# A change to a kernel

A Trainium2 kernel in raw Bass. Each change is traced through the code before it is run; then its result is given, and at the end why.

## The inputs

From the reference program:

~~~python
D_MODEL = 1024
BATCH = 1
SEQ = 256
DEPTH = 2
GRID_W = 64
CTX_LEN = 256
N_SUB = 3
D_FF = 2816
NA_HEADS = 8
NA_HEAD_DIM = 64
NA_KH = 8
NA_KW = 16
ML_HEADS = 4
ML_HEAD_DIM = 128
ML_CHUNK = 128
ROPE_THETA = 10000.0
SG_CHUNK = 128
SG_WIDTH = 2048
SG_GROUPS = 8
NA_WIDTH = NA_HEADS * NA_HEAD_DIM
ML_WIDTH = ML_HEADS * ML_HEAD_DIM
MIX_WIDTH = NA_WIDTH + ML_WIDTH
N_GATES = 4 * ML_HEADS
P_EVEN = 3 * NA_WIDTH + 4 * ML_WIDTH + N_GATES
SPLITS = (NA_WIDTH, 2 * NA_WIDTH, 3 * NA_WIDTH, 3 * NA_WIDTH + ML_WIDTH, 3 * NA_WIDTH + 2 * ML_WIDTH,
          3 * NA_WIDTH + 3 * ML_WIDTH, 3 * NA_WIDTH + 4 * ML_WIDTH)
N_EVEN = (DEPTH + 1) // 2
N_ODD = DEPTH // 2
EPS = 1e-6
HEAD_DIM = 64
BLOCK = 128
A_HEADS = 8
A_KV_HEADS = 2
WINDOW = 128
B_HEADS = 8
FOX_BIAS_INIT = 3.0
C_HEADS = 8
IDX_HEADS = 4
IDX_DIM = 64
DSA_TOPK_MAX = 256
D_HEADS = 8
MLA_Q_RANK = 256
MLA_KV_RANK = 128
MLA_NOPE = 64
MLA_ROPE = 32
MLA_V = 64
N_EXPERTS = 16
N_GROUPS = 4
TOPK_GROUPS = 1
def setup_inputs(seed=0):
    out = dict(first_inputs(seed))
    for name, value in second_inputs(seed + 1).items():
        if name != "x":
            out[name + "_2"] = value
    return out
def setup_inputs(seed=0):
    import zlib
    import numpy as np
    out = dict(_drawn_inputs(seed))
    spreads = {}
    factors = {'na_rpb': 8.0,
     'ml_head_g': 4.599,
     'sg_ln_g': 4.643,
     'sg_ln_b': 8.0,
     'even_b_f_2': 64.0,
     'even_sinks_2': 5.742,
     'odd_q_norm_2': 8.0,
     'odd_kv_norm_2': 8.0}
    for name, (base, spread) in spreads.items():
        noise = np.random.default_rng([zlib.crc32(name.encode()), seed]).standard_normal(out[name].shape)
        drawn = base * np.exp(spread * noise) if base else spread * noise
        out[name] = jnp.asarray(drawn.astype(out[name].dtype))
    for name, factor in factors.items():
        out[name] = (out[name] * factor).astype(out[name].dtype)
    return out
~~~

## The kernel

This version passes the check below. Parts that the changes do not touch are left out, as marked.

~~~python
from contextlib import ExitStack, nullcontext
import numpy as np
import concourse.bass as bass
from concourse import mybir
F32 = mybir.dt.float32
F32R = mybir.dt.float32r
I32 = mybir.dt.int32
ALU = mybir.AluOpType
ACT = mybir.ActivationFunctionType
AX = mybir.AxisListType
P = 128
D = 1024
KC = 8
T = 256
# ... lines 15 to 22 left out
ALPHA = float(4 ** 0.25)
# ... lines 24 to 30 left out
    def mark(self, *key):
        self.at[key] = self.count
# ... lines 33 to 35 left out
    def then_inc(self, sem, n):
        return self
# ... lines 38 to 52 left out
    def wait_ge(self, signal, *key):
        n = signal.count if not key else signal.at.get(key, 0) if self.counting else signal.at[key]
        if self.heard.get(signal, 0) < n:
            self.heard[signal] = n
            self.e.wait_ge(signal.sem, n)
# ... lines 58 to 62 left out
        self.block, self.ready = 2 * KC, []
# ... lines 64 to 68 left out
        out, self.ready = self.ready, []
# ... lines 70 to 72 left out
def program(nc, dram):
# ... lines 74 to 76 left out
    def sb(where, name, shape, dt=F32):
        return where.enter_context(nc.sbuf_tensor(name, shape, dt))
    result = signal("s_result")
    act_out = signal("s_act_out")
    dve_out = signal("s_dve_out")
# ... lines 82 to 89 left out
    const_in = {}
    banks = [ctx.enter_context(nc.psum_tensor(f"bank{i}", [P, 512], F32)) for i in range(8)]
    bank_of = {}
# ... lines 93 to 95 left out
    X = sb(ctx, "X", [P, KC, 2 * T])
    hh = sb(ctx, "hh", [P, KC, 2 * T], F32R)
    hl = sb(ctx, "hl", [P, KC, 2 * T], F32R)
# ... lines 99 to 107 left out
    def const(where, name, shape, view=None):
        const_in[name] = signal("s_c_" + name, 16)
# ... lines 110 to 113 left out
    ident = const(ctx, "ident", [P, P])
# ... lines 115 to 134 left out
        a.E = sb(where, f"E_{name}", [P, 4, n])
        a.ET = sb(where, f"ET_{name}", [P, 3, n])
        a.st = sb(where, f"st_{name}", [P, 4, units])
# ... lines 138 to 141 left out
        Y = sb(mx, "Y", [P, 2, D])
        with ExitStack() as ph:
            tmpm = sb(ph, "tmpm", [P, 4, T])
        na = Room()
# ... lines 146 to 148 left out
            na.vt = sb(ph, "vt", [P, 4, 512])
            na.bias = sb(ph, "bias", [P, 2, 2, T])
# ... lines 151 to 195 left out
        sg.st = sb(ph, "sst", [P, 2, 8])
    ffn_room(4, 1, 1, T, [(1, 2)])
    ev = Room()
    with ExitStack() as mx:
        ev.Y = sb(mx, "Y2", [P, 2, D])
        ev.qa = sb(mx, "e_qa", [P, 4, T])
        ev.ka = sb(mx, "e_ka", [P, T])
        ev.vA = sb(mx, "e_va", [P, 2, P])
        ev.qb = sb(mx, "e_qb", [P, 4, T])
        ev.kb = sb(mx, "e_kb", [P, 4, T])
        ev.vB = sb(mx, "e_vb", [P, 2, 512])
        ev.swm = const(mx, "swdist", [P, 2, T])
        ev.cam = const(mx, "causal", [P, 2, T])
        ev.snk = const(mx, "sinks", [P, 8], dram["sinks"].partition_broadcast(P))
        ev.bf = const(mx, "bf", [8, 1])
        ev.s8 = const(mx, "sel8", [8, 8, P])
        ev.fr = sb(mx, "e_fr", [8, 3, T])
        ev.on8 = sb(mx, "e_on8", [8, T])
        ev.cc = sb(mx, "e_cc", [P, 2, 8])
        ev.a = attention_room(mx, "ev", T, 32)
# ... lines 216 to 244 left out
    od = Room()
    with ExitStack() as mx:
        od.Y = sb(mx, "Y3", [P, 2, D])
        od.qc = sb(mx, "o_qc", [P, 4, T])
        od.kc = sb(mx, "o_kc", [P, T])
        od.qi = sb(mx, "o_qi", [P, 2, T])
        od.ki = sb(mx, "o_ki", [P, T])
        od.vw = sb(mx, "o_vw", [P, 2, P])
        od.wi = sb(mx, "o_wi", [P, 2, 4])
        od.kf = sb(mx, "o_kf", [P, 8, T])
        od.vD = sb(mx, "o_vd", [P, 2, 512])
        od.kr = sb(mx, "o_kr", [P, T])
        od.cq = sb(mx, "o_cq", [P, 3, T])
        od.ch = sb(mx, "o_ch", [P, 3, T], F32R)
        od.cl = sb(mx, "o_cl", [P, 3, T], F32R)
        od.qng = const(mx, "oqn", [P, 3])
        od.dist = const(mx, "dist", [P, 2, T])
        od.cam = const(mx, "causal2", [P, 2, T], dram["causal"])
        od.ocs = const(mx, "ocs", [P, 2, T])
        od.osw = const(mx, "oswap", [P, P])
        od.sc = sb(mx, "o_sc", [P, 2, T])
        od.wk = sb(mx, "o_wk", [P, 2, T])
        od.rl = sb(mx, "o_rl", [P, 2, T])
        od.eq = sb(mx, "o_eq", [P, T])
        od.cu = sb(mx, "o_cu", [P, T])
        od.m8 = sb(mx, "o_m8", [P, 8])
        od.cn = sb(mx, "o_cn", [P, 2])
        od.on = sb(mx, "o_on", [P, T])
        od.dd = sb(mx, "o_dd", [P, 2, T])
        od.rt = sb(mx, "o_rt", [P, 2, T])
        od.a = attention_room(mx, "od", T, 32)
    od.qf = X[:, :, T:2 * T]
    od.lsq = sq[:].rearrange("p a (b t) -> p (a b) t", b=2)
    moe_room(1)
    order = []
# ... lines 280 to 290 stand in the diff
    def half_rows(h):
        return slice(64 * (h % 2), 64 * (h % 2) + 64)
    def mvec(row, term):
        return MV[:, row, KC * term:KC * term + KC]
    def h_of(nm, terms, k):
        return ("hl", nm, (terms - 1) * KC + k)
    def tensor_program(e):
# ... lines 298 to 304 stand in the diff
        def claim(b, key, by, *drained):
            if b in st.drain:
                w.wait_ge(*st.drain[b])
            st.drain[b] = (by, *drained)
            bank_of[key] = b
            return banks[b]
        def bank(key, by, *drained):
            while st.turn % 8 in st.kept:
                st.turn += 1
            st.turn += 1
            return claim((st.turn - 1) % 8, key, by, *drained)
# ... lines 316 to 328 left out
        def pad():
            n = -st.tile % TILES
            if n:
                order[-1].extend([None] * n)
                result.mark("slab", st.tile // TILES)
                st.tile += n
# ... lines 335 to 341 left out
        def wmm(name, out, xh, xl, first, last, *key):
            h, l, slab = tiles([name])
            mm(out, h, xh, first, False)
            mm(out, h, xl, False, False)
            ended(mm(out, l, xh, False, last), slab, last, key)
# ... lines 347 to 400 left out
        def ffn(u, nm):
# ... lines 402 to 423 left out
            result.mark("h read", u)
            for k in (KC - 3, KC - 2, KC - 1):
# ... lines 426 to 438 stand in the diff
                    w.wait_ge(act_out, "exp", name, v)
# ... lines 440 to 479 stand in the diff
                for k in range(nk):
                    w.wait_ge(dve_out, *h(k))
                    wmm((name, d, k), b[:, 0:T], *part(k), k == 0, k == nk - 1, name, d)
                if after is not None and d:
                    after(d - 1)
            result.mark("h read", name)
            if after is not None:
                after(KC - 1)
        def h_part(k):
# ... lines 489 to 492 left out
        def sum_of(i, k, *x):
            w.wait_ge(dve_out, *x)
            ins = mm(st.sums[:, 0:T], ones[:], X[:, k, 0:T], k == 0, k == KC - 1)
            if k == KC - 1:
                ins.then_inc(*result("sum", i))
# ... lines 498 to 500 left out
        def mixer0():
# ... lines 502 to 504 left out
            project("min", 4, 4, 2 * T, h, dve_out, "nak")
            project_tok("min", 8, 512, 4, h, act_out, "nav")
            def logits(u, kd, qb, hd, b):
# ... lines 508 to 514 stand in the diff
            project("min", 4, 12, T, h, dve_out, "mq")
            project("min", 4, 16, 2 * T, h, dve_out, "mk")
# ... lines 517 to 575 left out
            for i in range(len(outs) + 2):
                if i < len(outs):
# ... lines 578 to 584 stand in the diff
                w.wait_ge(dve_out, "y gated", hd)
                turn_out("mix0", Y, 4 + hd)
# ... lines 587 to 590 left out
        def gating_mixer():
# ... lines 592 to 613 left out
            out_proj("sgout", lambda k: (zh[k // 8][:, k % 8, :], zl[k // 8][:, k % 8, :]), 16, lambda k: ("z", k))
            result.mark("sg phase")
# ... lines 616 to 656 stand in the diff
                for hd in range(4):
                    r = half_rows(hd)
# ... lines 659 to 664 left out
        def pump(n):
            for _ in range(n):
                next(st.selection, None)
        def odd_mixer():
# ... lines 669 to 721 left out
            def logits(u, kd, qb, hd, b):
                n = P * (qb + 1)
                if kd == "la":
                    w.wait_ge(dve_out, "okf")
                    return mm(b[:, 0:n], od.qf[0:96, hd, P * qb:P * qb + P], od.kf[0:96, hd, 0:n], True, True)
                if hd == 0 and qb == 0:
                    pump(100)
                r = half_rows(hd)
# ... lines 730 to 738 stand in the diff
            sums_begin(2)
            out_proj("wo1", h_part, KC, lambda k: ("turn l", "od", k), lambda d: sum_of(2, d, "wo1", d))
        def moe(l):
# ... lines 742 to 782 left out
            def group(g, n):
                S = n // P
# ... lines 785 to 886 left out
        st.host = True
        ffn(1, 0)
        st.host = False
# ... lines 890 to 913 left out
        assert st.tile % TILES == 0, st.tile
# ... lines 915 to 921 stand in the diff
                w.wait_ge(raw_in[i % NR], "slab", i)
                if i >= NB:
                    w.wait_ge(result, "slab", i - NB)
                e.activation(wh[i % NB][:], raw[i % NR][:], ACT.Copy).then_inc(*slab_high(i))
                st.split += 1
        def taken(n):
            for i in range(-(-st.tile // TILES), -(-(st.tile + n) // TILES)):
                split_upto(i + NB)
            st.tile += n
        def pad():
            st.tile += -st.tile % TILES
        def act(*a, key, **kw):
            w.wait_ge(act_out)
            e.activation(*a, **kw).then_inc(*act_out(*key))
# ... lines 936 to 959 left out
        def norm(nm, terms, tmp, *h_free):
            if h_free:
                w.wait_ge(result, "h read", *h_free)
            for u in range(KC * len(terms)):
                wi, k = divmod(u, KC)
                row, shift, _ = terms[wi]
# ... lines 966 to 968 left out
                e.activation(hh[:, k, T * wi:T * wi + T], tmp[:, u % 4, :], ACT.Identity,
                             bias=mvec(row, shift)[:, k:k + 1]).then_inc(*act_out("hh", nm, u))
        def ffn(u, nm):
            f = ffns[u]
            n = f.n
            for half, nf in enumerate(f.parts):
                f0 = sum(f.parts[:half])
                for i in range(f0, f0 + nf):
# ... lines 977 to 984 left out
                    e.activation(f.H[:, i - f0, :], f.f[:, i % 2, :], ACT.Copy).then_inc(*act_out("H", u, i))
# ... lines 986 to 989 left out
                    taken(nf)
# ... lines 991 to 1006 stand in the diff
                    w.wait_ge(result, "turned", name, v)
# ... lines 1008 to 1020 stand in the diff
            e.activation(hh[:, c, 0:T], banks[bank_of["turn", name, c]][:, 0:T], ACT.Copy).then_inc(*act_out("turn h", name, c))
        def mixer0():
            taken(4 * KC)
            taken(4 * KC)
            taken(4 * KC)
# ... lines 1026 to 1032 stand in the diff
            w.wait_ge(const_in["gateb"], 0)
            w.wait_ge(dve_out, "mixer0 phase 1")
# ... lines 1035 to 1046 left out
            for step in range(4):
                for d in range(2):
                    ch = seqs[d][step]
                    c = slice(P * ch, P * ch + P)
                    m0 = ml.mr[:, d, step:step + 1]
# ... lines 1052 to 1118 left out
        def gating_mixer():
# ... lines 1120 to 1127 left out
            def layer_norms():
                w.wait_ge(dve_out, "v mean")
                for q in range(2):
                    for half in range(2):
                        act(sq[:].rearrange("p a b -> p (a b)"), sg.v[:, q, D * half:D * half + D], ACT.Square,
                            bias=sg.st[:, q, 7:8], accum_out=sg.st[:, q, half:half + 1], key=("v square", q, half))
# ... lines 1134 to 1155 left out
        def scaled_parts(nm, bias, parts, h_free=()):
# ... lines 1157 to 1170 left out
        def even_mixer():
            taken(KC)
            w.wait_ge(result, "fg", 0)
            w.wait_ge(const_in["bf"], 0)
            w.wait_ge(dve_out, "ffn 4")
            w.wait_ge(result, "ffn 4")
            act(ev.fr[:, 0, :], banks[bank_of["fg", 0]][0:8, 0:T], ACT.Identity, bias=ev.bf[:], key=("fg", 0))
# ... lines 1178 to 1201 stand in the diff
                for h in range(4):
                    i = 4 * qb + h
# ... lines 1204 to 1210 left out
        def pump(n):
            for _ in range(n):
                next(st.selection, None)
        def odd_mixer():
# ... lines 1215 to 1240 left out
            for h in range(8):
                taken(2)
                w.wait_ge(result, "uq", h)
                e.activation(od.qf[:, h, :], banks[bank_of["uq", h]][:, 0:T], ACT.Copy,
                             scale=float(96.0 ** -0.5)).then_inc(*act_out("uq", h))
                pump(1)
            for h in range(8):
                taken(1)
                w.wait_ge(result, "ukvk", h)
                e.activation(od.kf[:, h, :], banks[bank_of["ukvk", h]][:, 0:T], ACT.Copy).then_inc(*act_out("ukvk", h))
                pump(1)
            taken(4)
            w.wait_ge(result, "ovd")
# ... lines 1254 to 1260 stand in the diff
            taken(8 * KC)
        def moe(l, *before):
# ... lines 1263 to 1272 left out
            def group(g, n):
                S = n // P
                blocks = [(s_, s_ == S - 1, slice(P * s_, P * s_ + P)) for s_ in range(S)]
# ... lines 1276 to 1364 left out
        moe(1, "odd phase")
        layer_norm(3, False)
# ... lines 1367 to 1373 stand in the diff
                i = st.split
                w.wait_ge(slab_high, i)
                e.tensor_tensor(wl[i % NB][:], raw[i % NR][:], wh[i % NB][:].bitcast(F32), ALU.subtract).then_inc(*slab_low(i))
                st.split += 1
        def taken(n):
            for i in range(-(-st.tile // TILES), -(-(st.tile + n) // TILES)):
                if st.host and i:
                    mod_sums()
                    for n_ in mods.advance(4):
                        mod_block(n_)
                split_upto(i + NB)
            st.tile += n
        def pad():
            st.tile += -st.tile % TILES
        def behind():
            w.wait_ge(dve_out)
# ... lines 1390 to 1444 left out
        def norm(nm, g, terms, n, tmp):
# ... lines 1446 to 1452 left out
            for u in range(U + 1):
# ... lines 1454 to 1464 left out
                if u:
                    wi, k = divmod(u - 1, KC)
                    c = slice(T * wi, T * wi + T)
                    row, shift, _ = terms[wi]
# ... lines 1469 to 1471 left out
        def ffn(u):
            f = ffns[u]
            n = f.n
            for half, nf in enumerate(f.parts):
# ... lines 1476 to 1493 left out
                for d in range(KC):
# ... lines 1495 to 1500 left out
                    for wi in range(len(f.terms)):
                        c = slice(T * wi, T * wi + T)
# ... lines 1503 to 1513 stand in the diff
                    behind()
                    e.tensor_reduce(mx, b[:, 0:n], AX.X, ALU.max).then_inc(*dve_out("mx", name, u))
                    behind()
                    if kd == "sw":
                        w.wait_ge(const_in["sinks"], 0)
# ... lines 1519 to 1526 stand in the diff
                    if kd == "sw":
                        e.tensor_tensor(rc, nm, ev.snk[:], ALU.add).then_inc(*dve_out("sink", v))
                        w.wait_ge(act_out, "sink", v)
                        e.tensor_tensor(sm, sm, rc, ALU.add).then_inc(*dve_out("sum", name, v))
                        behind()
# ... lines 1532 to 1554 stand in the diff
            for m in range(4):
                w.wait_ge(result, "naq", m)
                behind()
                e.tensor_scalar(na.qT[:, m, :], banks[bank_of["naq", m]][:, 0:T], 0.125, None, ALU.mult).then_inc(*dve_out("naq", m))
# ... lines 1559 to 1564 left out
            def bias_sum(u):
# ... lines 1566 to 1569 left out
                e.tensor_tensor(na.bias[:, 1, u % 2, :], na.bias[:, 0, u % 2, :], na.mask[:, u // 8, :],
                                ALU.add).then_inc(*dve_out("bias sum", u))
            def logits(u, kd, qb, h, b):
                if u == 0:
                    bias_sum(0)
                w.wait_ge(dve_out, "bias sum", u)
# ... lines 1576 to 1582 stand in the diff
            taken(KC)
            pad()
# ... lines 1585 to 1613 left out
            for step in range(4):
                for d in range(2):
# ... lines 1616 to 1622 left out
                    m0 = ml.mr[:, d, step:step + 1]
# ... lines 1624 to 1642 left out
                e.tensor_copy(ml.CC[:, o:o + 24], b[:, o:o + 24]).then_inc(*dve_out("cc", d, 0))
                for ch in (2, 3):
                    o = 48 * d + 12 * ch
                    e.tensor_copy(ml.CC[:, o:o + 8], b[:, o:o + 8]).then_inc(*dve_out("cc"))
# ... lines 1647 to 1652 left out
            def update(n, unit):
                step, d, h = unit
                x = 4 * d + h
                w.wait_ge(result, "outer", n)
                if n >= 16:
                    w.wait_ge(result, "num", n - 16)
                if n >= 8:
                    w.wait_ge(dve_out, "ct", n - 8)
                e.scalar_tensor_tensor(ml.CT[:, x, :], ml.CT[:, x, :], ml.APB[:, d, step, h:h + 1], banks[bank_of["outer", n]][:, 0:129],
                                       ALU.mult, ALU.add).then_inc(*dve_out("ct", n))
# ... lines 1663 to 1683 left out
                e.tensor_tensor(ml.SW[:, i % 3, :], ml.W[:, i % 3, :], b[:, 2 * P:3 * P], ALU.mult).then_inc(*dve_out("sw", i))
# ... lines 1685 to 1804 left out
        def even_mixer():
# ... lines 1806 to 1811 left out
            e.tensor_tensor(ev.fr[:, 0, :], ev.fr[:, 0, :], ev.fr[:, 1, :], ALU.subtract).then_inc(*dve_out("ev log f", 1))
            behind()
            e.tensor_tensor_scan(ev.fr[:, 1, :], ev.on8[:], ev.fr[:, 0, :], 0.0, ALU.mult, ALU.add).then_inc(*dve_out("cum +"))
            behind()
# ... lines 1816 to 1841 stand in the diff
                    slope = -float(np.float32(2.0) ** np.float32(-(h + 1)))
                    w.wait_ge(const_in["swdist"], 0)
                    e.scalar_tensor_tensor(b[:, 0:n], ev.swm[:, qb, 0:n], slope, b[:, 0:n], ALU.mult, ALU.add).then_inc(*dve_out("ev biased", u))
                else:
                    w.wait_ge(const_in["causal"], 0)
# ... lines 1847 to 1859 stand in the diff
            e.memset(od.on[:], 1.0).then_inc(*dve_out("on"))
            for qb in range(2):
# ... lines 1862 to 1878 left out
                for it in range(8):
                    behind()
                    e.max(od.m8[:], src).then_inc(*dve_out("top", qb, it))
                    if it < 7:
                        dst = od.wk[:, it % 2, 0:n]
# ... lines 1884 to 1912 left out
        def pump(n):
            for _ in range(n):
                next(st.selection, None)
        def odd_mixer():
# ... lines 1917 to 1923 left out
                e.tensor_copy(od.vw[:, q, :], banks[bank_of["ovw", q]][:, 0:P]).then_inc(*dve_out("ovw", q))
# ... lines 1925 to 1982 left out
            def logits(u, kd, qb, h, b):
                n = P * (qb + 1)
                if kd == "la":
                    w.wait_ge(const_in["causal2"], 0)
                    e.tensor_tensor(b[:, 0:n], b[:, 0:n], od.cam[:, qb, 0:n], ALU.add).then_inc(*dve_out("od biased", u))
                    return
                if h == 0 and qb == 0:
                    pump(100)
# ... lines 1991 to 1997 stand in the diff
            for d in range(KC):
                taken(KC)
                residual("wo1", d)
        def moe(l, *before):
# ... lines 2002 to 2020 left out
            src, dst, tmp = g4[0], g4[1], g4[2]
# ... lines 2022 to 2074 left out
            def group(g, n):
                S = n // P
# ... lines 2077 to 2136 left out
        st.host = True
        ffn(1)
        st.host = False
# ... lines 2140 to 2204 left out
        for l, before in ((0, "even phase"), (1, "odd phase")):
# ... lines 2206 to 2269 left out
    sw = np.zeros((P, P), f)
# ... lines 2271 to 2292 left out
    sw = np.zeros((P, P), f)
# ... lines 2294 to 2314 left out
    st = np.clip(col - 8, 0, 48)
# ... lines 2316 to 2366 left out
    qa = [(64 * h, 64 * h + 64) for c in range(4) for h in (c, c + 4)]
    ein = cols(ei, qa + [(512, 2304), (2304, 2312), 120])
# ... lines 2369 to 2416 left out
~~~

## The check

Each version is built for the chip and then run in the instruction-level simulator with its race detector on. The run must end, and the outputs must be finite and agree with the reference within bounds. A version can fail by a data race, a semaphore race, a deadlock, NaN or inf, wrong values, a read of memory that it has not written, or a refusal by the build. The simulator fills memory that was never written with NaN and refuses most reads of bytes that still belong to an earlier tile.

## Change 1, to the kernel above

~~~diff
--- before.py
+++ after.py
@@ -280,11 +280,10 @@
     seqs = [[2, 3, 0, 1], [3, 2, 1, 0]]
     pairs = [(step, d, h) for step in range(2) for d in range(2) for h in range(4)]
     outs = [(step, d, h) for step in (2, 3) for d in range(2) for h in range(4)]
-    LBANK = (0, 1, 6, 7)
     def units_of(kinds):
         return [(kd, qb, h) for kd in kinds for qb in range(2) for h in range(8)]
     NA = units_of(["na"])
-    EV = units_of(["sw", "fo"])
+    EV = units_of(["sw"]) + [("fo", qb, h) for half in range(2) for qb in range(2) for h in range(4 * half, 4 * half + 4)]
     OD = units_of(["la", "ds"])
     def keys_of(kd, qb):
         return 4 if kd == "na" else qb + 1
@@ -298,7 +297,7 @@
         w = Lane(e)
         order.clear()
         st = Room()
-        st.tile, st.turn, st.kept, st.drain, st.host = 0, 0, set(), {}, False
+        st.tile, st.turn, st.kept, st.drain, st.host, st.units = 0, 0, set(), {}, False, iter(())
         mods = ModSums()
         def mm(out, lhsT, rhs, start, stop):
             return e.matmul(out, lhsT, rhs, start=start, stop=stop, skip_group_check=True)
@@ -426,13 +425,13 @@
                 square_sum(nm + 1, n, k)
         def norm_began(nm):
             st.kept.remove(bank_of["ssq", nm])
-        def attention(name, units, a, logits, values, *ready):
-            for u in range(len(units) + 5):
+        def attention(name, units, a, logits, values, pv_banks):
+            for u in range(len(units) + 4):
                 if u < len(units):
                     kd, qb, h = units[u]
-                    b = claim(LBANK[u % 4], ("logit", name, u), act_out, "exp", name, u)
+                    b = claim(u % 2, ("logit", name, u), act_out, "exp", name, u)
                     logits(u, kd, qb, h, b).then_inc(*result("logit", name, u))
-                v = u - 3
+                v = u - 2
                 if 0 <= v < len(units):
                     kd, qb, h = units[v]
                     b = claim(2 + v % 2, ("turned", name, v), act_out, "ET", name, v)
@@ -440,40 +439,41 @@
                     for k in range(keys_of(kd, qb)):
                         ins = e.transpose(b[:, P * k:P * k + P], a.E[:, v % 4, P * k:P * k + P], ident[:])
                     ins.then_inc(*result("turned", name, v))
-                v = u - 5
+                v = u - 4
                 if 0 <= v:
                     kd, qb, h = units[v]
-                    if h == 0:
-                        claim(4 + qb, ("pv", name, v + 7), dve_out, "y", name, kd, qb)
-                    if v == 0:
-                        for signal_, *key in ready:
-                            w.wait_ge(signal_, *key)
+                    b = banks[pv_banks[v // 8 % len(pv_banks)]]
+                    if v % 8 == 0:
+                        claim(pv_banks[v // 8 % len(pv_banks)], ("pv", name, v // 8), dve_out, "y", name, v // 8)
                     nk = keys_of(kd, qb)
                     w.wait_ge(act_out, "ET", name, v)
+                    o = 64 * (v % 8)
                     for k in range(nk):
-                        ins = mm(banks[4 + qb][:, 64 * h:64 * h + 64], a.ET[:, v % 3, P * k:P * k + P], values(kd, h, k),
-                                 k == 0, k == nk - 1)
+                        ins = mm(b[:, o:o + 64], a.ET[:, v % 3, P * k:P * k + P], values(kd, h, k), k == 0, k == nk - 1)
                     ins.then_inc(*result("pv", name, v))
-                if name == "od":
-                    pump(2)
+                yield
+        def attend(n):
+            for _ in range(n):
+                next(st.units, None)
         def turn_out(name, y, c):
             b = bank(("turn", name, c), dve_out, "turn l", name, c)
             for q in range(2):
                 ins = e.transpose(b[:, P * q:P * q + P], y[:, q, P * c:P * c + P], ident[:])
             ins.then_inc(*result("turn", name, c))
-        def project(name, chunks, c0, n, h, by, *key):
-            for m in range(chunks):
+        def project(name, chunks, c0, n, h, by, *key, m0=0):
+            for m in range(m0, m0 + chunks):
                 b = bank((*key, m), by, *key, m)
                 for k in range(KC):
                     w.wait_ge(dve_out, *h(k))
                     wmm((name, c0 + m, k), b[:, 0:n], hh[:, k, 0:n], hl[:, k, 0:n], k == 0, k == KC - 1, *key, m)
-        def project_tok(name, c0, ncol, blocks, h, by, *key):
+        def project_tok(name, c0, ncol, blocks, h, by, *key, steps=0):
             bs = [bank((*key, q), by, *key, q) for q in range(blocks)]
             for k in range(KC):
                 w.wait_ge(dve_out, *h(k))
                 wmov([(name, c0 + m, k) for m in range(ncol // P)], [b[:, 0:ncol] for b in bs],
                      [hh[:, k, P * q:P * q + P] for q in range(blocks)],
                      [hl[:, k, P * q:P * q + P] for q in range(blocks)], k == 0, k == KC - 1, *key)
+                attend(steps)
         def out_proj(name, part, nk, h, after=None):
             for d in range(KC):
                 b = bank((name, d), dve_out, name, d)
@@ -508,7 +508,11 @@
                 r = half_rows(hd)
                 w.wait_ge(dve_out, "nak", 3)
                 return mm(b[:], na.qT[r, hd // 2, P * qb:P * qb + P], na.kT[r, hd // 2, :], True, True)
-            attention("na", NA, na.a, logits, lambda kd, hd, k: na.vt[:, k, 64 * hd:64 * hd + 64], (act_out, "nav", 3))
+            def values(kd, hd, k):
+                w.wait_ge(act_out, "nav", 3)
+                return na.vt[:, k, 64 * hd:64 * hd + 64]
+            for _ in attention("na", NA, na.a, logits, values, (4, 5)):
+                pass
             result.mark("mixer0 phase 1")
             project("mgate", 1, 0, 2 * T, h, act_out, "mgate")
             pad()
@@ -578,7 +582,7 @@
                     weights(i)
                 if i >= 2:
                     numerator(i - 2)
-            w.wait_ge(dve_out, "y", "na", "na", 1)
+            w.wait_ge(dve_out, "y", "na", 1)
             for c in range(4):
                 turn_out("mix0", Y, c)
             for hd in range(4):
@@ -616,41 +620,85 @@
         def even_mixer():
             def h(k):
                 return ("sp", 6, k)
+            def logits(u, kd, qb, hd, b):
+                n = P * (qb + 1)
+                if kd == "sw":
+                    r = slice(64 * (hd // 4), 64 * (hd // 4) + 64)
+                    w.wait_ge(dve_out, "eqa", 3)
+                    w.wait_ge(dve_out, "eka", 0)
+                    return mm(b[:, 0:n], ev.qa[r, hd % 4, P * qb:P * qb + P], ev.ka[r, 0:n], True, True)
+                r = half_rows(hd)
+                w.wait_ge(dve_out, "ekb", hd // 2)
+                mm(b[:, 0:n], ev.qb[r, hd // 2, P * qb:P * qb + P], ev.kb[r, hd // 2, 0:n], True, False)
+                w.wait_ge(const_in["sel8"], 0)
+                w.wait_ge(dve_out, "cum")
+                return mm(b[:, 0:n], ev.s8[:, hd, :], ev.fr[:, 2, 0:n], False, True)
+            def values(kd, hd, k):
+                if kd == "sw":
+                    w.wait_ge(act_out, "eva", 1)
+                    return ev.vA[:, k, 64 * (hd // 4):64 * (hd // 4) + 64]
+                w.wait_ge(act_out, "evb", 1)
+                return ev.vB[:, k, 64 * hd:64 * hd + 64]
+            st.kept.update(range(5))
             project("ein", 1, 18, T, h, act_out, "fg")
+            project("ein", 1, 4, T, h, dve_out, "eka")
             project("ein", 4, 0, T, h, dve_out, "eqa")
-            project("ein", 1, 4, T, h, dve_out, "eka")
             project_tok("ein", 5, P, 2, h, act_out, "eva")
-            project("ein", 4, 6, T, h, dve_out, "eqb")
-            project("ein", 4, 10, T, h, dve_out, "ekb")
-            project_tok("ein", 14, 512, 2, h, act_out, "evb")
-            result.mark("h read", "ein")
-            pad()
+            st.units = attention("ev", EV, ev.a, logits, values, (4,))
+            project_tok("ein", 14, 512, 2, h, act_out, "evb", steps=1)
             b = bank(("ecc",), dve_out, "ecc")
             w.wait_ge(dve_out, "cum")
             for q in range(2):
                 ins = e.transpose(b[:, 8 * q:8 * q + 8], ev.fr[:, 1, P * q:P * q + P], ident[0:8, 0:8])
             ins.then_inc(*result("ecc"))
-            def logits(u, kd, qb, hd, b):
-                n = P * (qb + 1)
-                if kd == "sw":
-                    r = slice(64 * (hd // 4), 64 * (hd // 4) + 64)
-                    w.wait_ge(dve_out, "ekb", 3)
-                    return mm(b[:, 0:n], ev.qa[r, hd % 4, P * qb:P * qb + P], ev.ka[r, 0:n], True, True)
-                r = half_rows(hd)
-                mm(b[:, 0:n], ev.qb[r, hd // 2, P * qb:P * qb + P], ev.kb[r, hd // 2, 0:n], True, False)
-                w.wait_ge(const_in["sel8"], 0)
-                return mm(b[:, 0:n], ev.s8[:, hd, :], ev.fr[:, 2, 0:n], False, True)
-            def values(kd, hd, k):
-                if kd == "sw":
-                    return ev.vA[:, k, 64 * (hd // 4):64 * (hd // 4) + 64]
-                return ev.vB[:, k, 64 * hd:64 * hd + 64]
-            attention("ev", EV, ev.a, logits, values, (act_out, "evb", 1))
-            w.wait_ge(dve_out, "y", "ev", "fo", 1)
-            for c in range(KC):
-                turn_out("ev", ev.Y, c)
+            for m in range(4):
+                project("ein", 1, 6, T, h, dve_out, "eqb", m0=m)
+                attend(2)
+                project("ein", 1, 10, T, h, dve_out, "ekb", m0=m)
+                attend(2)
+            result.mark("h read", "ein")
+            pad()
+            def turned(i, b):
+                w.wait_ge(dve_out, "y", "ev", (0, 1, 2, 3)[i] if i > 1 else 1)
+                for c in range(2):
+                    for q in range(2):
+                        ins = e.transpose(b[:, T * c + P * q:T * c + P * q + P], ev.Y[:, q, T * i + P * c:T * i + P * c + P], ident[:])
+                ins.then_inc(*result("turn", "ev", i))
+            def part(d, b, k0, k1, *key):
+                for k in range(k0, k1):
+                    w.wait_ge(dve_out, "turn l", "ev", k // 2)
+                    wmm(("wo0", d, k), b, hh[:, k, T:2 * T], hl[:, k, T:2 * T], k == 0, k == KC - 1, "wo0", d)
+            def where(d):
+                return banks[5 + d // 2][:, T * (d % 2):T * (d % 2) + T]
+            for i in range(2):
+                turned(i, bank(("turn", "ev", i), dve_out, "turn l", "ev", i))
+            for d in range(0, 6, 2):
+                claim(5 + d // 2, ("wo0", d), dve_out, "wo0", d + 1)
+                bank_of["wo0", d + 1] = 5 + d // 2
+            for d in range(6):
+                part(d, where(d), 0, 4)
+                attend(1)
+                if d == 2:
+                    turned(2, claim(3, ("turn", "ev", 2), dve_out, "turn l", "ev", 2))
+            for d in range(6):
+                part(d, where(d), 4, 6)
+                attend(1)
+            attend(100)
+            st.kept.difference_update(range(5))
+            st.kept.update((5, 6, 7))
+            turned(3, bank(("turn", "ev", 3), dve_out, "turn l", "ev", 3))
             result.mark("even phase")
             sums_begin(0)
-            out_proj("wo0", h_part, KC, lambda k: ("turn l", "ev", k), lambda d: sum_of(0, d, "wo0", d))
+            ends = [bank(("wo0", d), dve_out, "wo0", d)[:, 0:T] for d in (6, 7)]
+            for d in (6, 7):
+                part(d, ends[d - 6], 0, 6)
+            for d in range(KC):
+                part(d, where(d) if d < 6 else ends[d - 6], 6, KC)
+                if d:
+                    sum_of(0, d - 1, "wo0", d - 1)
+            result.mark("h read", "wo0")
+            sum_of(0, KC - 1, "wo0", KC - 1)
+            st.kept.difference_update((5, 6, 7))
         def selection():
             for qb in range(2):
                 n = P * (qb + 1)
@@ -730,9 +778,12 @@
                 w.wait_ge(act_out, "okc", 0)
                 return mm(b[:, 0:n], od.qc[r, hd // 2, P * qb:P * qb + P], od.kc[r, 0:n], True, True)
             def values(kd, hd, k):
+                w.wait_ge(act_out, "ovd", 1)
+                w.wait_ge(dve_out, "ovw", 1)
                 return od.vD[:, k, 64 * hd:64 * hd + 64] if kd == "la" else od.vw[:, k, 0:64]
-            attention("od", OD, od.a, logits, values, (act_out, "ovd", 1), (dve_out, "ovw", 1))
-            w.wait_ge(dve_out, "y", "od", "ds", 1)
+            for _ in attention("od", OD, od.a, logits, values, (4, 5)):
+                pump(2)
+            w.wait_ge(dve_out, "y", "od", 3)
             for c in range(KC):
                 turn_out("od", od.Y, c)
             result.mark("odd phase")
@@ -915,7 +966,7 @@
     def scalar_program(e):
         w = Lane(e)
         st = Room()
-        st.tile, st.split, st.selection = 0, 0, iter(())
+        st.tile, st.split, st.selection, st.units = 0, 0, iter(()), iter(())
         def split_upto(n):
             while st.split < min(n, len(order)):
                 i = st.split
@@ -991,16 +1042,8 @@
             for d in (KC - 2, KC - 1):
                 square(nm + 1, n, d, dve_out, "x", u, half, d)
         def attention(name, units, a):
-            for u in range(len(units) + 5):
-                if u < len(units):
-                    kd, qb, h = units[u]
-                    n = P * keys_of(kd, qb)
-                    w.wait_ge(dve_out, "nm", name, u)
-                    if u >= 4:
-                        w.wait_ge(result, "turned", name, u - 4)
-                    e.activation(a.E[:, u % 4, 0:n], banks[LBANK[u % 4]][:, 0:n], ACT.Exp, bias=a.st[:, 1, u:u + 1],
-                                 accum_out=a.st[:, 2, u:u + 1]).then_inc(*act_out("exp", name, u))
-                v = u - 3
+            for u in range(len(units) + 4):
+                v = u - 2
                 if 0 <= v < len(units):
                     kd, qb, h = units[v]
                     n = P * keys_of(kd, qb)
@@ -1008,13 +1051,23 @@
                     if v >= 3:
                         w.wait_ge(result, "pv", name, v - 3)
                     e.activation(a.ET[:, v % 3, 0:n], banks[2 + v % 2][:, 0:n], ACT.Copy).then_inc(*act_out("ET", name, v))
-                v = u - 5
-                if v >= 0 and units[v][0] == "sw" and units[v][2] == 7:
+                if u < len(units):
+                    kd, qb, h = units[u]
+                    n = P * keys_of(kd, qb)
+                    w.wait_ge(dve_out, "nm", name, u)
+                    if u >= 4:
+                        w.wait_ge(result, "turned", name, u - 4)
+                    e.activation(a.E[:, u % 4, 0:n], banks[u % 2][:, 0:n], ACT.Exp, bias=a.st[:, 1, u:u + 1],
+                                 accum_out=a.st[:, 2, u:u + 1]).then_inc(*act_out("exp", name, u))
+                v = u - 4
+                if v >= 0 and units[v][0] == "sw" and v % 8 == 7:
                     rc = a.st[:, 3, v - 7:v + 1]
                     w.wait_ge(dve_out, "sink", v)
                     e.activation(rc, rc, ACT.Exp).then_inc(*act_out("sink", v))
-                if name == "od":
-                    pump(2)
+                yield
+        def attend(n):
+            for _ in range(n):
+                next(st.units, None)
         def turn_out(name, c, h_free):
             w.wait_ge(result, "turn", name, c)
             w.wait_ge(result, "h read", *h_free)
@@ -1026,7 +1079,8 @@
             w.wait_ge(result, "nav")
             for q in range(4):
                 act(na.vt[:, q, :], banks[bank_of["nav", q]][:], ACT.Copy, key=("nav", q))
-            attention("na", NA, na.a)
+            for _ in attention("na", NA, na.a):
+                pass
             act_out.mark("mixer0 phase 1")
             taken(KC)
             w.wait_ge(result, "mgate", 0)
@@ -1178,24 +1232,41 @@
             act(ev.fr[:, 1, :], ev.fr[:, 0, :], ACT.Abs, key=("ev softplus", 0))
             act(ev.fr[:, 1, :], ev.fr[:, 1, :], ACT.Exp, scale=-1.0, key=("ev softplus", 1))
             act(ev.fr[:, 1, :], ev.fr[:, 1, :], ACT.Ln, bias=1.0, key=("ev softplus", 2))
+            taken(KC)
             taken(4 * KC)
-            taken(KC)
             taken(KC)
             w.wait_ge(result, "eva")
             for q in range(2):
                 act(ev.vA[:, q, :], banks[bank_of["eva", q]][:, 0:P], ACT.Copy, key=("eva", q))
-            taken(4 * KC)
-            taken(4 * KC)
-            taken(4 * KC)
+            st.units = attention("ev", EV, ev.a)
+            for k in range(KC):
+                taken(4)
+                attend(1)
             w.wait_ge(result, "evb")
             for q in range(2):
-                act(ev.vB[:, q, :], banks[bank_of["evb", q]][:], ACT.Copy, key=("evb", q))
+                e.activation(ev.vB[:, q, :], banks[bank_of["evb", q]][:], ACT.Copy).then_inc(*act_out("evb", q))
+            for m in range(8):
+                taken(KC)
+                attend(2)
             pad()
-            attention("ev", EV, ev.a)
-            for c in range(KC):
-                turn_out("ev", c, ["ein"])
+            def turned(i):
+                w.wait_ge(result, "turn", "ev", i)
+                e.activation(hh[:, 2 * i:2 * i + 2, T:2 * T], banks[bank_of["turn", "ev", i]][:].rearrange("p (c t) -> p c t", c=2),
+                             ACT.Copy).then_inc(*act_out("turn h", "ev", i))
+            for i in range(2):
+                turned(i)
+            for d in range(6):
+                taken(4)
+                attend(1)
+                if d == 2:
+                    turned(2)
+            for d in range(6):
+                taken(2)
+                attend(1)
+            attend(100)
+            turned(3)
             act_out.mark("even phase")
-            taken(8 * KC)
+            taken(2 * 6 + 2 * KC)
         def selection():
             for qb in range(2):
                 n = P * (qb + 1)
@@ -1254,7 +1325,8 @@
             for q in range(2):
                 e.activation(od.vD[:, q, :], banks[bank_of["ovd", q]][:], ACT.Copy).then_inc(*act_out("ovd", q))
             pad()
-            attention("od", OD, od.a)
+            for _ in attention("od", OD, od.a):
+                pump(2)
             for c in range(KC):
                 turn_out("od", c, ["oin"])
             act_out.mark("odd phase")
@@ -1367,7 +1439,7 @@
     def vector_program(e):
         w = Lane(e)
         st = Room()
-        st.tile, st.split, st.host, st.selection = 0, 0, False, iter(())
+        st.tile, st.split, st.host, st.selection, st.units = 0, 0, False, iter(()), iter(())
         mods = ModSums()
         def split_upto(n):
             while st.split < min(n, len(order)):
@@ -1503,11 +1575,11 @@
                         e.scalar_tensor_tensor(X[:, d, c], b[:, c], HG[:, wi, d:d + 1], X[:, d, c], ALU.mult,
                                                ALU.add).then_inc(*dve_out("x", u, half, d))
         def attention(name, units, a, logits, out):
-            for u in range(len(units) + 5):
+            for u in range(len(units) + 4):
                 if u < len(units):
                     kd, qb, h = units[u]
                     n = P * keys_of(kd, qb)
-                    b = banks[LBANK[u % 4]]
+                    b = banks[u % 2]
                     mx, nm = a.st[:, 0, u:u + 1], a.st[:, 1, u:u + 1]
                     w.wait_ge(result, "logit", name, u)
                     logits(u, kd, qb, h, b)
@@ -1519,8 +1591,8 @@
                         e.tensor_scalar(nm, mx, ev.snk[:, h:h + 1], -1.0, ALU.max, ALU.mult).then_inc(*dve_out("nm", name, u))
                     else:
                         e.tensor_scalar(nm, mx, -1.0, None, ALU.mult).then_inc(*dve_out("nm", name, u))
-                v = u - 5
-                if v >= 0 and units[v][2] == 7:
+                v = u - 4
+                if v >= 0 and v % 8 == 7:
                     kd, qb, h = units[v]
                     nm, sm, rc = (a.st[:, r, v - 7:v + 1] for r in (1, 2, 3))
                     w.wait_ge(act_out, "exp", name, v)
@@ -1532,23 +1604,28 @@
                     e.reciprocal(rc, sm).then_inc(*dve_out("rc", name, v))
                     w.wait_ge(result, "pv", name, v)
                     behind()
-                    e.tensor_tensor(out(kd, qb).rearrange("p (h d) -> p h d", d=64),
-                                    banks[4 + qb][:].rearrange("p (h d) -> p h d", d=64),
-                                    rc.unsqueeze(2).to_broadcast([P, 8, 64]), ALU.mult).then_inc(*dve_out("y", name, kd, qb))
-                if name == "od":
-                    pump(2)
+                    y, n = out(v // 8)
+                    e.tensor_tensor(y, banks[bank_of["pv", name, v // 8]][:].rearrange("p (q h d) -> p q h d", q=n, d=64),
+                                    rc.rearrange("p (q h) -> p q h", q=n).unsqueeze(3).to_broadcast([P, n, 8 // n, 64]),
+                                    ALU.mult).then_inc(*dve_out("y", name, v // 8))
+                yield
+        def attend(n):
+            for _ in range(n):
+                next(st.units, None)
+        def heads_of(y, qb, c):
+            return y[:, qb, c:c + 512].rearrange("p (q h d) -> p q h d", q=1, d=64), 1
         def turn_out(name, c):
             w.wait_ge(act_out, "turn h", name, c)
             e.tensor_tensor(hl[:, c, 0:T], banks[bank_of["turn", name, c]][:, 0:T], hh[:, c, 0:T].bitcast(F32),
                             ALU.subtract).then_inc(*dve_out("turn l", name, c))
-        def residual(name, d, scale=None):
-            b = banks[bank_of[name, d]]
+        def residual(name, d, scale=None, o=0):
+            b = banks[bank_of[name, d]][:, o:o + T]
             w.wait_ge(result, name, d)
             behind()
             if scale is None:
-                e.scalar_tensor_tensor(X[:, d, 0:T], X[:, d, 0:T], ALPHA, b[:, 0:T], ALU.mult, ALU.add).then_inc(*dve_out(name, d))
+                e.scalar_tensor_tensor(X[:, d, 0:T], X[:, d, 0:T], ALPHA, b, ALU.mult, ALU.add).then_inc(*dve_out(name, d))
             else:
-                e.scalar_tensor_tensor(X[:, d, 0:T], b[:, 0:T], scale[:, d:d + 1], X[:, d, 0:T], ALU.mult,
+                e.scalar_tensor_tensor(X[:, d, 0:T], b, scale[:, d:d + 1], X[:, d, 0:T], ALU.mult,
                                        ALU.add).then_inc(*dve_out(name, d))
         def mixer0():
             taken(4 * KC)
@@ -1576,7 +1653,8 @@
                 e.tensor_tensor(b[:, 0:T], b[:, 0:T], na.bias[:, 1, u % 2, :], ALU.add).then_inc(*dve_out("biased", u))
                 if u < 15:
                     bias_sum(u + 1)
-            attention("na", NA, na.a, logits, lambda kd, qb: Y[:, qb, 0:512])
+            for _ in attention("na", NA, na.a, logits, lambda g: heads_of(Y, g, 0)):
+                pass
             dve_out.mark("mixer0 phase 1")
             w.wait_ge(act_out, "mixer0 phase 1")
             w.wait_ge(result, "mixer0 phase 1")
@@ -1816,26 +1894,14 @@
             e.tensor_scalar(ev.fr[:, 2, :], ev.fr[:, 1, :], -1.0, None, ALU.mult).then_inc(*dve_out("cum"))
             w.wait_ge(act_out, "ffn 4")
             w.wait_ge(result, "ffn 4")
-            def evac(chunks, key, dst, scale=None):
-                taken(chunks * KC)
-                for m in range(chunks):
-                    b = banks[bank_of[key, m]]
-                    w.wait_ge(result, key, m)
-                    behind()
-                    if scale is None:
-                        e.tensor_copy(dst(m), b[:, 0:T]).then_inc(*dve_out(key, m))
-                    else:
-                        e.tensor_scalar(dst(m), b[:, 0:T], scale, None, ALU.mult).then_inc(*dve_out(key, m))
-            evac(4, "eqa", lambda m: ev.qa[:, m, :], 0.125)
-            evac(1, "eka", lambda m: ev.ka[:])
-            taken(KC)
-            evac(4, "eqb", lambda m: ev.qb[:, m, :], 0.125)
-            evac(4, "ekb", lambda m: ev.kb[:, m, :])
-            taken(4 * KC)
-            pad()
-            w.wait_ge(result, "ecc")
-            behind()
-            e.tensor_copy(ev.cc[:], banks[bank_of["ecc",]][:, 0:16].rearrange("p (q h) -> p q h", q=2)).then_inc(*dve_out("ecc"))
+            def evac(key, m, dst, scale=None):
+                taken(KC)
+                b = banks[bank_of[key, m]]
+                w.wait_ge(result, key, m)
+                if scale is None:
+                    e.tensor_copy(dst, b[:, 0:T]).then_inc(*dve_out(key, m))
+                else:
+                    e.tensor_scalar(dst, b[:, 0:T], scale, None, ALU.mult).then_inc(*dve_out(key, m))
             def logits(u, kd, qb, h, b):
                 n = P * (qb + 1)
                 if kd == "sw":
@@ -1847,13 +1913,47 @@
                     w.wait_ge(dve_out, "ecc")
                     e.scalar_tensor_tensor(b[:, 0:n], b[:, 0:n], ev.cc[:, qb, h:h + 1], ev.cam[:, qb, 0:n], ALU.add,
                                            ALU.add).then_inc(*dve_out("ev biased", u))
-            attention("ev", EV, ev.a, logits, lambda kd, qb: ev.Y[:, qb, 0:512] if kd == "sw" else ev.Y[:, qb, 512:D])
-            for c in range(KC):
-                turn_out("ev", c)
+            def out(g):
+                if g < 2:
+                    return heads_of(ev.Y, g, 0)
+                o = 512 + T * (g - 2)
+                return ev.Y[:, :, o:o + T].rearrange("p q (h d) -> p q h d", d=64), 2
+            evac("eka", 0, ev.ka[:])
+            for m in range(4):
+                evac("eqa", m, ev.qa[:, m, :], 0.125)
+            taken(KC)
+            st.units = attention("ev", EV, ev.a, logits, out)
+            for k in range(KC):
+                taken(4)
+                attend(1)
+            w.wait_ge(result, "ecc")
+            e.tensor_copy(ev.cc[:], banks[bank_of["ecc",]][:, 0:16].rearrange("p (q h) -> p q h", q=2)).then_inc(*dve_out("ecc"))
+            for m in range(4):
+                evac("eqb", m, ev.qb[:, m, :], 0.125)
+                attend(2)
+                evac("ekb", m, ev.kb[:, m, :])
+                attend(2)
+            pad()
+            def turned(i):
+                w.wait_ge(act_out, "turn h", "ev", i)
+                e.tensor_tensor(hl[:, 2 * i:2 * i + 2, T:2 * T], banks[bank_of["turn", "ev", i]][:].rearrange("p (c t) -> p c t", c=2),
+                                hh[:, 2 * i:2 * i + 2, T:2 * T].bitcast(F32), ALU.subtract).then_inc(*dve_out("turn l", "ev", i))
+            for i in range(2):
+                turned(i)
+            for d in range(6):
+                taken(4)
+                attend(1)
+                if d == 2:
+                    turned(2)
+            for d in range(6):
+                taken(2)
+                attend(1)
+            attend(100)
+            turned(3)
             dve_out.mark("even phase")
+            taken(2 * 6 + 2 * KC)
             for d in range(KC):
-                taken(KC)
-                residual("wo0", d)
+                residual("wo0", d, None, T * (d % 2) if d < 6 else 0)
         def selection():
             def tick(ins, *key):
                 ins.then_inc(*dve_out("sel", *key))
@@ -1991,7 +2091,8 @@
                 slope = -float(np.float32(2.0) ** np.float32(-(h + 1)))
                 w.wait_ge(dve_out, "dd")
                 e.scalar_tensor_tensor(b[:, 0:n], od.dd[:, qb, 0:n], slope, b[:, 0:n], ALU.mult, ALU.add).then_inc(*dve_out("od biased", u))
-            attention("od", OD, od.a, logits, lambda kd, qb: od.Y[:, qb, 512:D] if kd == "la" else od.Y[:, qb, 0:512])
+            for _ in attention("od", OD, od.a, logits, lambda g: heads_of(od.Y, g % 2, 512 if g < 2 else 0)):
+                pump(2)
             for c in range(KC):
                 turn_out("od", c)
             dve_out.mark("odd phase")
~~~

### Trace

1. The diff in order.
- `LBANK` goes. `EV` reorders the "fo" units to heads 0-3 (qb 0, then 1), then heads 4-7. `st.units` is new.
- Tensor `attention` becomes a generator: logits in banks 0/1, transposes in 2/3, pv in `pv_banks`, with lags 2 and 4. `attend(n)` advances it.
- `project` gains `m0`, and `project_tok` gains `steps`.
- mixer0 drains the "na" generator, and its y key is now group 1.
- `even_mixer` on the tensor side keeps banks 0-4 out of rotation, interleaves attention with "evb", "eqb" and "ekb", then with `wo0` partial sums held in banks 5-7. Turn-outs come in pairs into columns T:2T of `hh`/`hl`.
- The odd mixer drives its generator with a `for` loop and calls `pump(2)` in its body.
- Scalar: ET now comes before exp in a step, with the same interleaving. Vector: y is written per group of eight, `residual` takes a column offset, same interleaving.

2. Group shapes. "fo" group 2 is units 16..23: qb 0 heads 0-3, then qb 1 heads 0-3. Tensor puts unit v at `o = 64 * (v % 8)`, so the bank reads (q=2, h=4, d=64). Vector's `out(2)` gives `ev.Y[:, :, 512:768]` as p q h d with n = 2, and `rc` is split the same way. Groups 0 and 1 use `heads_of(ev.Y, g, 0)`. For "od", g = 0..3 gives `g % 2` as qb, at column 512 for g < 2 and 0 after. These match the unit order.

3. Slots in the generator. Does logit u overwrite bank u%2 too early? `claim(u % 2, ..., act_out, "exp", name, u)` makes logit u wait for exp u-2. E slot u%4 waits for "turned" u-4, and ET slot v%3 waits for "pv" v-3. In step u the tensor lane needs exp u-2 (scalar step u-2) and ET u-4 (scalar step u-2). Scalar step u needs nm u, from vector step u, and turned u-2, from tensor step u. No cycle arises inside the generator. The single pv bank 4 for "ev" is claimed at v = 8, in step 12, and waits for y of group 0. Vector writes that in step 11, so it holds.

4. Are the "fo" operands ready? Eight attends run with "evb" (u = 0..7). Then each m gives two attends after eqb and two after ekb: u = 8..11, 12..15, 16..19, 20..23. Units 16 and 17 come after eqb 2 and use heads 0 and 1, which need chunk 0; units 18 and 19 use heads 2 and 3, which need chunk 1. Tensor waits for "ekb", hd//2, and vector wrote the matching eqb chunk earlier on the same counted signal. The "ecc" copy precedes unit 16 on vector, and its transpose comes after u = 7 on tensor. Closed.

5. Turn-outs 0 and 1. `turned(i)` waits for `"y", "ev", 1` when i is 0 or 1. Group 1 ends at v = 15, so vector writes it in step u = 19. All three engines have run 24 attends (u = 0..23) by then. Ready.

6. Turn-out 2. Does its y exist when it is reached? The attend count on tensor is 8 + 16 = 24, then the loop `for d in range(6): part(...); attend(1); if d == 2: turned(2, ...)`.
- d = 0 runs u = 24.
- d = 1 runs u = 25.
- d = 2 runs u = 26.
- Then `turned(2)` executes `w.wait_ge(dve_out, "y", "ev", 2)`.

The first `next` runs u = 0, so 27 calls cover u = 0..26.
Vector writes y of group 2 where `v = u - 4` and `v % 8 == 7`, that is v = 23 and u = 27. It also needs `w.wait_ge(result, "pv", name, v)` with v = 23, which tensor issues at its own `v = u - 4`, again u = 27. Both are one step beyond what has been issued.

7. Could vector run ahead and supply it? Its loop is `taken(4); attend(1); if d == 2: turned(2)`. After u = 26 it waits for `act_out, "turn h", "ev", 2`. Scalar has the same loop, and its `turned(2)` waits for `result, "turn", "ev", 2`. Tensor increments that only on the last transpose inside `turned(2)`, behind the wait for y 2. So tensor waits for vector, vector for scalar, and scalar for tensor. No part of pv 23 has been issued by tensor either. The Trainium skill's debugging page names an unsatisfiable set of semaphore waits as a usual cause of a kernel-level hang.
Could the `heard` test in `Lane.wait_ge` skip the wait? It skips only a value already waited for. Tensor's latest y wait is for group 1 and the following dve waits concern work issued before y 2, so the count for y 2 is higher. The wait is emitted.

8. Turn-out 3 for comparison: `attend(100)` exhausts the generator, 36 steps, before `turned(3)`. Group 3 ends at v = 31, u = 35, so that one is in order.

9. The `wo0` partial sums. Do two open sums share a bank safely? `where(d)` gives banks[5 + d//2], columns 0:256 or 256:512. `part(0, ..., 0, 4)` starts at k = 0. `part(1, ..., 0, 4)` starts with first = True in the same bank 5. The Trainium skill on PSUM states that a first matmul clears the written bits of the entire 2 KiB bank on the written quadrants. The later `part(0, ..., 4, 6)` has first False at k = 4, finds its bits clear and overwrites the sum over k = 0..3. Chunks d = 0, 2 and 4 would lose that half of their sums. This is a second fault giving finite wrong values, but the run must get past step 7 to show it.

10. Weighing. The cyclic wait at `turned(2)` is met on every schedule, because each engine's stream is fixed, and it comes before the outputs exist. The lost partial sums would be wrong values at the comparison, which is not reached. The forecast is a deadlock in the even mixer, with tensor stopped at the wait for y group 2.

Verdict before the run: it deadlocks (chance of passing: 2 in 100).

### Result

The version deadlocked.

~~~text
DeadlockException: Deadlock detected!
simulate(): machine quiescent with 58 timeline(s) still parked — deadlock:
  core 0 I-1229: parked on SemWait { wait: SyncWait { sync_type: semaphore, id: 101, ant_name: Some("s_act_out"), wait_mode: sem_ge_imm, wait_value: Some(596), wait_reg: None }, receive_overhead_ns: 8 }
  core 0 I-20851: parked on SemWait { wait: SyncWait { sync_type: semaphore, id: 102, ant_name: Some("s_dve_out"), wait_mode: sem_ge_imm, wait_value: Some(1105), wait_reg: None }, receive_overhead_ns: 29 }
~~~

## Trying a fix

Steps 6 and 7 found the cycle, the likely source of the parked waits on s_act_out 596 and s_dve_out 1105; the message names no engines. turned(2) needs step 27, one attend later, in all three programs. Step 9's lost sums in banks 5 to 7 need mending too.

~~~diff
--- before.py
+++ after.py
@@ -668,5 +668,5 @@
                 for k in range(k0, k1):
                     w.wait_ge(dve_out, "turn l", "ev", k // 2)
-                    wmm(("wo0", d, k), b, hh[:, k, T:2 * T], hl[:, k, T:2 * T], k == 0, k == KC - 1, "wo0", d)
+                    wmm(("wo0", d, k), b, hh[:, k, T:2 * T], hl[:, k, T:2 * T], k == 0 and d not in (1, 3, 5), k == KC - 1, "wo0", d)
             def where(d):
                 return banks[5 + d // 2][:, T * (d % 2):T * (d % 2) + T]
@@ -679,5 +679,5 @@
                 part(d, where(d), 0, 4)
                 attend(1)
-                if d == 2:
+                if d == 3:
                     turned(2, claim(3, ("turn", "ev", 2), dve_out, "turn l", "ev", 2))
             for d in range(6):
@@ -1259,5 +1259,5 @@
                 taken(4)
                 attend(1)
-                if d == 2:
+                if d == 3:
                     turned(2)
             for d in range(6):
@@ -1944,5 +1944,5 @@
                 taken(4)
                 attend(1)
-                if d == 2:
+                if d == 3:
                     turned(2)
             for d in range(6):
@@ -1952,6 +1952,9 @@
             turned(3)
             dve_out.mark("even phase")
-            taken(2 * 6 + 2 * KC)
+            taken(2 * 6)
             for d in range(KC):
+                if d % 2 == 0:
+                    taken(4)
+                w.wait_ge(result, "wo0", d + 1 - d % 2)
                 residual("wo0", d, None, T * (d % 2) if d < 6 else 0)
         def selection():
~~~

At d == 3 step 27 has issued pv 23 and y 2, and bank 3 waits for ET 25. Only d = 0, 2 and 4 now clear banks 5 to 7, so neighbours keep their sums. Vector reads a shared bank after both sums end, and takes tiles in pairs of chunks so that slab splitting never waits on a sum blocked by residual. The new waits follow tensor's order; left-out slab sizes and helpers remain the risk. Chance of passing: 84 in 100.

The patched version passed the check.

The run confirms that the patched version ends with values in bounds (it was not run on a chip). The patch cures both faults and keeps the interleaving. It gives up the overlap of each even chunk's `residual` with the next chunk's last matmuls. For d = 6 the added wait on chunk 7 is more order than needed, since `ends` lie in separate banks. Splitting `taken(2 * 6 + 2 * KC)` guards against left-out slab sizes; no run shows it necessary.

## Why change 1 failed

The deciding rule comes from the code: each engine's stream is fixed, so a wait ahead of the only work that can satisfy it never opens. Before the change all attention steps were issued before the first `turn_out`, and `out_proj` gave each `wo0` sum its own `bank` call, with one start and one reader.

A chip would hang too. For the second fault, the Trainium skill's PSUM page gives the rule: a start clears the bits of the whole bank on the quadrants it writes, so of sums open at once in disjoint columns of one bank and quadrant, only the first issued may start it. A bank zeroed beforehand, with no start at all, serves as well; a sum that is complete loses nothing by a later start.

The trace in hindsight. The forecast was right. Steps 6 and 7 decided it; the recount gives the same 27 calls, u = 0..26, against the needed u = 27.

The deadlock and the pass bear out the cycle, which the printed loops show, although the patch changed several things at once; they do not test step 9. In the patched version `k == 0 and d not in (1, 3, 5)` starts each shared bank once, but the effect of that fault alone was not run.

The trace missed a further hazard: `residual` for an even d below 6 waited only for its own chunk, while tensor could still write d + 1 in the same bank. The patched version waits for `d + 1 - d % 2`; this hazard alone was also not run.

To carry over. When a staged loop is advanced by hand between other work, count the steps issued on every engine before each consumer and compare them with the lagged step that produces its input. When two sums share a PSUM bank, check also which matmul starts the bank and when its reader begins.
